# Two-layer trunk combining block-sparse attention with chunked gated linear attention

A Trainium2 kernel in Tile, and a series of changes to it. Each change is traced through the code, then its result is given.

Each of two layers normalises 512 rows, transposes them into `hT`, projects them with packed weights, runs a gated linear attention and a three-branch attention, and closes with an output projection and a residual. Most weights stream from HBM through `raw` and are split into a high part and a residual, so that three matmuls in PSUM, as in `split3`, form each product. Most projections are generators in `queue`, which `fill` and `need` advance between the attention steps, so the tensor engine has work while the other engines compute softmax terms. Attention weights of the `ks` and `kw` branches are block-transposed into `T`, stored to `dr` in DRAM and loaded back as `PT`. The tensor engine keeps the written order through `manual_schedule`; slots of the tagged pools and tracked dependencies order everything else.

## The inputs

The reference program's inputs, by name, type and shape:

~~~text
x: float32 [1, 512, 1024]
g_pre: float32 [2, 1024]
w_in: float32 [2, 1024, 5416]
cmp_pos_k: float32 [2, 32, 64]
cmp_w1_k: float32 [2, 32, 64, 128]
cmp_w2_k: float32 [2, 128, 64]
cmp_pos_v: float32 [2, 32, 64]
cmp_w1_v: float32 [2, 32, 64, 128]
cmp_w2_v: float32 [2, 128, 64]
gla_w_a: float32 [2, 16, 256]
gla_b_a: float32 [2, 256]
gla_g_norm: float32 [2, 128]
w_up_nsa: float32 [2, 512, 1024]
w_up_gla: float32 [2, 512, 1024]
w_out: float32 [2, 1024, 1024]
g_post: float32 [2, 1024]
~~~

## The kernel

This version passes the check below.

~~~python
from contextlib import ExitStack
import numpy as np
import concourse.bass as bass
import concourse.tile as tile
from concourse import mybir
from concourse._compat import with_exitstack
F32 = mybir.dt.float32
F32R = mybir.dt.float32r
BF = mybir.dt.bfloat16
I32 = mybir.dt.int32
AF = mybir.ActivationFunctionType
OP = mybir.AluOpType
X = mybir.AxisListType.X
PSUM = bass.MemoryType.PSUM
L, S, D = 2, 512, 1024
KT = D // 128
ST = S // 128
NEG = -1e30
EPS = 1e-6
Q0, KC0, VC0, KS0, VS0, KW0, VW0, NG0, NZ0 = 0, 512, 640, 768, 896, 1024, 1152, 1280, 1304
GQ0, GK0, GV0, GA0, GR0, MG0 = 1816, 2072, 2328, 2840, 2856, 3368
def _pair_cols(base):
    return [np.concatenate([base + p * 64 + np.arange(64), base + (p + 4) * 64 + np.arange(64)])
            for p in range(4)]
def _plan():
    c = [("A0", 888), ("A1", 888), ("A2", 592)]
    c += [(f"gv{i}", 1024) for i in range(4)]
    c += [(n, 1024) for n in ("gq0", "gk0", "gq1", "gk1", "kc", "vc", "gr0", "w1k0", "w1k1", "w1v0",
                              "w1v1", "ks", "kw", "q0", "gr1", "gr2", "gr3", "q1", "nz0", "q2", "nz1", "q3",
                              "nz2", "nz3")]
    for f in range(8):
        c += [(f"mgg{f}", 1024), (f"ug{f}", 512)]
    for f in range(8):
        c += [(f"mgn{f}", 1024), (f"un{f}", 512)]
        if f >= 2:
            c += [(f"wo{f - 2}", 1024)]
    c += [(f"wo{k}", 1024) for k in (6, 7)]
    off, o = {}, 0
    for n, w in c:
        off[n] = (o, w)
        o += w
    return c, off, o
PLAN, OFF, WTOT = _plan()
ORDER = [n for n, _ in PLAN]
FILL = [(1.6, 1.6, 1.6, 1.6), (1.0, 0.7, 0.9, 1.0), (1.2, 1.0, 1.0, 1.0), (1.5, 1.2, 1.5, 1.8), (1.3, 1.0, 1.0, 1.0)]
SP_POSK, SP_POSV, SP_W2K, SP_W2V, SP_BA, SP_GN, SP_TOT = 0, 32, 64, 128, 192, 194, 195
@with_exitstack
def trunk(ctx, tc, x, wpk, sp, gvec, cs, wa, out):
    nc = tc.nc
    sb = {}
    def pool(name, bufs):
        sb[name] = ctx.enter_context(tc.tile_pool(name=name, bufs=bufs))
    pool("const", 1)
    pool("hT", 4)
    pool("hl", 6)
    pool("oT", 16)
    pool("g", 12)
    pool("a", 18)
    pool("raw", 3)
    pool("p", 8)
    pool("T", 1)
    pool("PT", 2)
    pool("th", 2)
    pool("sm", 4)
    psp = {n: ctx.enter_context(tc.tile_pool(name="ps_" + n, bufs=b, space=PSUM))
           for n, b in (("mm", 3), ("s", 2), ("t", 2), ("o", 1))}
    dram = ctx.enter_context(tc.tile_pool(name="dram", bufs=1, space=bass.MemoryType.DRAM))
    cnt = [0]
    def new(pl, shape=(128, 512), dt=F32, tag=None, bufs=None):
        cnt[0] += 1
        kw = {} if bufs is None else {"bufs": bufs}
        return sb[pl].tile(list(shape), dt, tag=tag or pl, name=f"{tag or pl}_{cnt[0]}", **kw)
    def ps(tag):
        cnt[0] += 1
        return psp[tag].tile([128, 512], F32, tag=tag, name=f"ps_{tag}_{cnt[0]}")
    def const(shape, dt, name):
        return sb["const"].tile(list(shape), dt, tag=name, name=name)
    mm, tp = nc.tensor.matmul, nc.tensor.transpose
    V, A, G = nc.vector, nc.scalar, nc.gpsimd
    dma = nc.sync.dma_start
    ident = const((128, 128), F32, "ident")
    G.memset(ident, 1.0)
    G.affine_select(out=ident, in_=ident, compare_op=OP.is_equal, fill=0.0, base=0,
                    pattern=[[-1, 128]], channel_multiplier=1)
    mhalf = const((128, 16), F32, "mhalf")
    G.memset(mhalf, -0.5)
    x1 = dram.tile([S, D], F32, name="x1")
    SEQ = [(l, n) for l in range(L) for n in ORDER]
    POS = {k: i for i, k in enumerate(SEQ)}
    ready = {}
    issued = [0]
    def load(i):
        l, n = SEQ[i]
        off, w = OFF[n]
        src = wpk[l][:, off:off + w]
        if n.startswith("w1"):
            t = [new("a"), new("a")]
            for h in range(2):
                dma(t[h], src[:, h * 512:(h + 1) * 512])
            ready[l, n] = t
            return
        r = new("raw", (128, 1024))
        dma(r[:, :w], src)
        if n.startswith("wo") or n in ("gv0", "gv3", "gq0", "gk0"):
            pl = "a" if n < "wo4" and n > "wo" else "oT"
            parts = []
            for h in range(2):
                H, Lo = new(pl, dt=F32R), new(pl, dt=F32R)
                rr = r[:, h * 512:(h + 1) * 512]
                A.copy(H, rr)
                V.tensor_sub(Lo, rr, H.bitcast(F32))
                parts.append((H, Lo))
            ready[l, n] = parts
            return
        H, Lo = new("hl", (128, 1024), F32R), new("hl", (128, 1024), F32R)
        A.copy(H[:, :w], r[:, :w])
        (G if i == 1 else V).tensor_tensor(Lo[:, :w], r[:, :w], H[:, :w].bitcast(F32), op=OP.subtract)
        ready[l, n] = (H, Lo)
    def issue(i):
        while issued[0] <= min(i, len(SEQ) - 1):
            load(issued[0])
            issued[0] += 1
    def get(l, n, ahead=2):
        issue(POS[l, n] + ahead)
        return ready.pop((l, n))
    def split3(o, w, h, first, last):
        mm(o, w[0], h[0], start=first, stop=False)
        mm(o, w[0], h[1], start=False, stop=False)
        mm(o, w[1], h[0], start=False, stop=last)
    def fm(l, n, hT, then):
        w = get(l, n)
        o = ps("mm")
        for k in range(KT):
            if type(w) is list:
                wk = [t[:, k % 4 * 128:(k % 4 + 1) * 128] for t in w[k // 4]]
            else:
                wk = [t[:, k * 128:(k + 1) * 128] for t in w]
            split3(o, wk, hT(k), k == 0, k == KT - 1)
            if k == KT - 1:
                then(o)
            yield 0.64
    def rsqrt_mean(ssum, n, width, scale=1.0):
        ms = new("sm", (128, 4), tag="ms")
        V.tensor_scalar(ms[:, :n], ssum, 1.0 / width / scale ** 2, EPS / scale ** 2, op0=OP.mult, op1=OP.add)
        r = new("sm", (128, 4), tag="rs")
        G.tensor_tensor(r[:, :n], ms[:, :n], mhalf[:, :n], op=OP.pow)
        return r
    def load_rows(l, which):
        t = [new("p") for _ in range(2)]
        for h in range(2):
            dma(t[h], gvec[l, which, h * 512:(h + 1) * 512].partition_broadcast(128))
        return t
    def norm_rows(xh, gpre):
        q2 = new("sm", (128, 2), tag="q2")
        xn = [new("p") for _ in range(2)]
        A.activation(xn[0], xh[0], AF.Square, accum_out=q2[:, 0:1])
        V.scalar_tensor_tensor(xn[1], xh[1], 1.0, xh[1], op0=OP.mult, op1=OP.mult, accum_out=q2[:, 1:2])
        qs = new("sm", (128, 1), tag="qs")
        V.tensor_add(qs, q2[:, 0:1], q2[:, 1:2])
        rs = rsqrt_mean(qs, 1, D)
        for h in range(2):
            V.scalar_tensor_tensor(xn[h], xh[h], rs[:, 0:1], gpre[h], op0=OP.mult, op1=OP.mult)
        return xn
    def to_hT(s, xn, HT):
        for h in range(2):
            b = ps("t")
            for j in range(4):
                tp(b[:, j * 128:(j + 1) * 128], xn[h][:, j * 128:(j + 1) * 128], ident)
            b4 = b.rearrange("p (j n) -> p j n", j=4)
            dH = HT[0][h][:, :, s * 128:(s + 1) * 128]
            A.copy(dH, b4)
            V.tensor_sub(HT[1][h][:, :, s * 128:(s + 1) * 128], b4, dH.bitcast(F32))
    def new_hT():
        return [[new("hT", (128, 4, 512), F32R) for _ in range(2)] for _ in range(2)]
    def load_x(src, s, pl="p"):
        xh = [new(pl) for _ in range(2)]
        for h in range(2):
            dma(xh[h], src[s * 128:(s + 1) * 128, h * 512:(h + 1) * 512])
        return xh
    ctx.enter_context(tc.manual_schedule(engines={mybir.EngineType.PE}))
    HT = new_hT()
    xh = load_x(x, 0, "g")
    issue(POS[0, "A0"])
    gpre = load_rows(0, 0)
    xn = norm_rows(xh, gpre)
    def masks():
        tmp = new("g")
        ident_b = const((128, 128), BF, "ident_b")
        V.tensor_copy(ident_b, ident)
        cmask = const((128, 512), BF, "cmask")
        G.memset(tmp, 0.0)
        G.affine_select(out=tmp[:, 384:512], in_=tmp[:, 384:512], compare_op=OP.is_ge, fill=-NEG, base=0,
                        pattern=[[-1, 128]], channel_multiplier=1)
        V.tensor_copy(cmask, tmp)
        pmask = const((128, 4, 2, 32), BF, "pmask")
        t4 = tmp[:, 0:256].rearrange("p (i g j) -> p i g j", i=4, g=2)
        G.affine_select(out=t4, in_=t4, compare_op=OP.is_ge, fill=-NEG, base=-31,
                        pattern=[[128, 4], [0, 2], [-16, 32]], channel_multiplier=1)
        V.tensor_copy(pmask, t4)
        valid = const((128, 1), F32, "valid")
        G.memset(valid, 1.0)
        G.affine_select(out=valid, in_=valid, compare_op=OP.is_ge, fill=0.0, base=-31,
                        pattern=[[0, 1]], channel_multiplier=1)
        gmask = const((128, 128), I32, "gmask")
        G.memset(gmask, 1)
        G.affine_select(out=gmask, in_=gmask, compare_op=OP.is_ge, fill=0, base=0,
                        pattern=[[1, 128]], channel_multiplier=-1)
        G.memset(gmask[0:64, 64:128], 0)
        zero = new("g")[:, 0:128]
        G.memset(zero, 0.0)
        kbd = const((128, 64), F32, "kbd")
        G.memset(kbd, 0.0)
        vbd = [const((128, 128), F32R, f"vbd{i}") for i in range(2)]
        for t in vbd:
            V.tensor_copy(t, zero)
        hidk = const((128, 2, 32), F32, "hidk")
        G.memset(hidk, 0.0)
        hidv = const((128, 2, 32), F32, "hidv")
        G.memset(hidv, 0.0)
        cst = const((128, 2, 512), F32, "cst")
        dma(cst, cs)
        cos, sin = cst[:, 0], cst[:, 1]
        return ident_b, cmask, pmask, valid, gmask, kbd, vbd, hidk, hidv, cos, sin
    late = []
    for l in range(L):
        HTl = HT
        def hT(k):
            return HTl[0][k // 4][:, k % 4], HTl[1][k // 4][:, k % 4]
        def hTs(k, s):
            a, b = hT(k)
            return a[:, s * 128:(s + 1) * 128], b[:, s * 128:(s + 1) * 128]
        spt = new("const", (128, SP_TOT), tag="spt")
        dma(spt, sp[l])
        queue, done = [], set()
        def put(name, gen):
            queue.append((name, gen))
        credit = [0.0]
        def fill(us):
            credit[0] += us
            while credit[0] > 0.3 and queue:
                credit[0] -= step(*queue[0])
        def step(name, gen):
            try:
                return next(gen)
            except StopIteration:
                queue.pop(0)
                done.add(name)
                return 0.0
        def need(name):
            while name not in done:
                step(*queue[0])
        vsw = [new("a", (128, 2, 256)) for _ in range(2)]
        gt = new("sm", (128, 4, 24), tag="gt", bufs=1)
        ga = new("sm", (128, 4, 16), tag="ga", bufs=1)
        def proj_A(s, between=None):
            o = ps("mm")
            for k in range(KT):
                if k == 4 and between:
                    between()
                sl = slice((k % 3) * 296, (k % 3) * 296 + 296)
                w = ready[l, f"A{k // 3}"]
                split3(o[:, :296], hTs(k, s), (w[0][:, sl], w[1][:, sl]), k == 0, k == KT - 1)
            V.tensor_copy(ga[:, s], o[:, 280:296])
            A.activation(gt[:, s], o[:, 256:280], AF.Tanh, scale=0.5)
            A.copy(vsw[s // 2][:, s % 2], o[:, 0:256])
        gv = []
        def proj_gv(s):
            o = ps("mm")
            for k in range(KT):
                w = wgv[k // 2]
                if type(w) is list:
                    w = w[k % 2]
                else:
                    w = [t[:, (k % 2) * 512:(k % 2) * 512 + 512] for t in w]
                split3(o, hTs(k, s), w, k == 0, k == KT - 1)
            t = new("g")
            A.copy(t, o)
            gv.append(t)
        if l == 0:
            to_hT(0, xn, HT)
            issue(POS[0, "A1"])
            xn1 = norm_rows(load_x(x, 1, "g"), gpre)
            issue(POS[0, "A2"])
            for s in range(ST):
                if s + 1 < ST:
                    xn = xn1 if s == 0 else norm_rows(load_x(x, s + 1, "g"), gpre)
                    proj_A(s, lambda: to_hT(s + 1, xn, HT))
                else:
                    proj_A(s)
            ident_b, cmask, pmask, valid, gmask, kbd, vbd, hidk, hidv, cos, sin = masks()
        else:
            issue(POS[l, "A2"])
            for s in range(ST):
                proj_A(s, late.pop() if s == ST - 2 else None)
        for i in range(3):
            ready.pop((l, f"A{i}"))
        wgv = [get(l, f"gv{i}", ahead=3 - i) for i in range(4)]
        wa_f, wa_s, gaT = new("p"), new("p", dt=F32R), new("p", dt=F32R)
        zz = new("p")
        G.memset(zz, 0.0)
        dma(wa_f[0:16, 0:256], wa[l])
        A.copy(gaT[0:96], zz[0:96])
        A.copy(wa_s[0:96, 0:256], zz[0:96, 0:256])
        A.copy(wa_s[0:16, 0:256], wa_f[0:16, 0:256])
        A.copy(wa_s[64:80, 0:256], wa_f[0:16, 0:256])
        V.tensor_sub(wa_s[32:48, 0:256], wa_f[0:16, 0:256], wa_s[0:16, 0:256].bitcast(F32))
        rmask = new("p")
        G.memset(rmask, 1.0)
        G.memset(rmask[:, 0:512:64], 0.0)
        proj_gv(0)
        b = ps("t")
        for s in range(ST):
            tp(b[0:16, s * 128:(s + 1) * 128], ga[:, s], ident)
        A.copy(gaT[0:16], b[0:16])
        A.copy(gaT[32:48], b[0:16])
        V.tensor_sub(gaT[64:80], b[0:16], gaT[0:16].bitcast(F32))
        V.tensor_scalar(gt, gt, 0.5, 0.5, op0=OP.mult, op1=OP.add)
        proj_gv(1)
        issue(POS[l, "gq0"])
        bc, qg, kg, khT, kh_, dec, e123 = [], [], [], [], [], [], []
        for t in range(2):
            o = ps("s")
            mm(o, wa_s[0:96, t * 128:(t + 1) * 128], gaT[0:96], start=True, stop=True)
            z = new("p")
            A.activation(z, o, AF.Identity, bias=spt[:, SP_BA + t:SP_BA + t + 1])
            e = new("p")
            V.scalar_tensor_tensor(e, z, -1.0, z, op0=OP.mult, op1=OP.min)
            A.activation(e, e, AF.Exp)
            A.activation(e, e, AF.Ln, bias=1.0)
            V.scalar_tensor_tensor(z, z, 0.0, e, op0=OP.min, op1=OP.subtract)
            bt = new("g")
            V.tensor_tensor_scan(bt, rmask, z, 0.0, op0=OP.mult, op1=OP.add)
            bc.append(bt)
            if t == 0:
                issue(POS[l, "gk0"])
        for t in range(2):
            b3 = bc[t].rearrange("p (c n) -> p c n", c=8)
            e1, e2, e3 = new("p"), new("p"), new("p")
            V.tensor_sub(e3.rearrange("p (c n) -> p c n", c=8),
                         b3[:, :, 63:64].to_broadcast([128, 8, 64]), b3)
            A.activation(e1, bc[t], AF.Exp, scale=1.0 / 16)
            A.activation(e2, bc[t], AF.Exp, scale=-1.0 / 16)
            A.activation(e3, e3, AF.Exp, scale=1.0 / 16)
            dc = new("sm", (128, 8), tag="dec")
            V.tensor_copy(dc, e1.rearrange("p (c n) -> p c n", c=8)[:, :, 63])
            dec.append(dc)
            e123.append((e1, e2, e3))
        proj_gv(2)
        proj_gv(3)
        def take_gq(t):
            def f(o):
                q_ = new("g")
                V.scalar_tensor_tensor(q_, o, 0.125, e123[t][0], op0=OP.mult, op1=OP.mult)
                qg.append(q_)
            return f
        def take_gk(t):
            def f(o):
                _, e2, e3 = e123[t]
                V.tensor_mul(e3, o, e3)
                k_ = new("g")
                V.tensor_mul(k_, o, e2)
                kg.append(k_)
            return f
        def swish2(pl, dst, i):
            def f(o):
                th = new("th")
                A.activation(th, o, AF.Tanh, scale=0.5)
                dst[i] = new(pl)
                V.scalar_tensor_tensor(dst[i], th, 1.0, o, op0=OP.add, op1=OP.mult)
            return f
        blk = []
        def take_blk(pos):
            def f(o):
                o = o.rearrange("p (j m two) -> p m j two", m=8, two=2)
                E = [new("a"), new("a")]
                for c in range(2):
                    e4 = E[c].rearrange("p (m g j) -> p m g j", m=8, g=2)
                    G.memset(e4[:, :, :, 31:32], 0.0)
                    for g in range(2):
                        for l2 in range(2):
                            pc = pos + l2 * 16 + c * 8
                            V.tensor_tensor(e4[l2 * 64:(l2 + 1) * 64, :, g, 0:31],
                                            o[g * 64:(g + 1) * 64, :, c:c + 31, l2],
                                            spt[g * 64:(g + 1) * 64, pc:pc + 8].unsqueeze(2).to_broadcast([64, 8, 31]),
                                            op=OP.add)
                blk.append(E)
            return f
        hs_ = []
        def cmp_hidden():
            hp = ps("mm")
            w1 = [[t for i in range(2) for t in get(l, f"w1{n}{i}", ahead=0)] for n in "kv"]
            hs = new("p")
            for m in range(16):
                for i in range(2):
                    mm(hp[i * 64:(i + 1) * 64, 0:128], blk[i][m // 8][:, m % 8 * 64:(m % 8 + 1) * 64],
                       w1[i][m // 4][:, (m % 4) * 128:(m % 4 + 1) * 128], start=(m == 0), stop=(m == 15),
                       skip_group_check=True)
                if m == 15:
                    A.activation(hs[:, 0:128], hp[:, 0:128], AF.Tanh, scale=0.5)
                    V.scalar_tensor_tensor(hs[:, 128:256], hs[:, 0:128], 1.0, hp[:, 0:128], op0=OP.add, op1=OP.mult)
                if m % 2:
                    yield 0.5
            hs_.append(hs)
        def cmp_turn():
            hb = ps("t")
            tp(hb[:, 0:128], hs_[0][:, 128:256], ident)
            for i, hid in enumerate((hidk, hidv)):
                A.mul(hid, hb[:, i * 64:(i + 1) * 64].rearrange("p (g j) -> p g j", g=2), 0.5)
            yield 0.1
        def cmp_out():
            c = ps("o")
            c2 = c[:, 64:128]
            for g in range(2):
                mm(c[g * 64:(g + 1) * 64, 0:32], spt[:, SP_W2K:SP_W2K + 64], hidk[:, g], start=True, stop=True)
            mm(c2[0:64], hidv.rearrange("p g j -> p (g j)"), spt[:, SP_W2V:SP_W2V + 64], start=True, stop=True)
            for g in range(2):
                A.copy(kbd[g * 64:(g + 1) * 64, g * 32:g * 32 + 31], c[g * 64:(g + 1) * 64, 0:31])
                rg, cg = slice(g * 32, (g + 1) * 32), slice(g * 64, (g + 1) * 64)
                for i in range(2):
                    r2 = slice(i * 64 + g * 32, i * 64 + (g + 1) * 32)
                    A.copy(vbd[0][r2, cg], c2[rg, 0:64])
                for i in range(2):
                    r2 = slice(i * 64 + g * 32, i * 64 + (g + 1) * 32)
                    V.tensor_sub(vbd[1][r2, cg], c2[rg, 0:64], vbd[0][rg, cg].bitcast(F32))
            yield 0.5
        def rope(src):
            sw = new("p")
            for i in range(4):
                j = i ^ 1
                dma(sw[i * 32:(i + 1) * 32], src[j * 32:(j + 1) * 32])
            V.tensor_mul(sw, sw, sin)
            r_ = new("p")
            G.tensor_tensor(r_, src, cos, op=OP.mult)
            V.tensor_add(r_, r_, sw)
            return r_
        keys = []
        first = [new("a", (128, 2, 2, 128), F32R) for _ in range(2)]
        def take_keys(o):
            kf = new("p")
            A.copy(kf, o)
            kr = rope(kf)
            kk = []
            for g in range(2):
                kh, kl = new("a", dt=F32R), new("a", dt=F32R)
                src = kr[g * 64:(g + 1) * 64]
                A.copy(kh[0:64], src)
                A.copy(kh[64:128], src)
                V.tensor_sub(kl[g * 64:(g + 1) * 64], src, kh[g * 64:(g + 1) * 64].bitcast(F32))
                G.tensor_copy(first[g][:, 0, len(keys)], kh[:, 0:128])
                G.tensor_copy(first[g][g * 64:(g + 1) * 64, 1, len(keys)], kl[g * 64:(g + 1) * 64, 0:128])
                kk.append((kh, kl))
            keys.append(kk)
        PR = [[None, None, None, None] for _ in range(4)]
        def take_q(p):
            def f(o):
                qn = new("a")
                A.mul(qn, o, -0.125)
                qr = rope(qn)
                qst = []
                for g in range(2):
                    q_ = new("a", dt=F32R)
                    src = qr[g * 64:(g + 1) * 64]
                    A.copy(q_[g * 64:(g + 1) * 64], src)
                    V.tensor_sub(q_[(1 - g) * 64:(2 - g) * 64], src, q_[g * 64:(g + 1) * 64].bitcast(F32))
                    qst.append(q_)
                PR[p][0:2] = qn, qst
            return f
        grs = [None] * 4
        oTg = [None] * 4
        osb = []
        def turn_gla(h):
            t, r = h // 2, h % 2
            bk = ps("t")
            for s in range(ST):
                i = s // 2 * 2 + r
                tp(bk[:, s * 128:(s + 1) * 128],
                   osb[i][:, (t * 2 + s % 2) * 128:(t * 2 + s % 2 + 1) * 128], ident)
            f_ = new("p")
            V.scalar_tensor_tensor(f_, bk, spt[:, SP_GN:SP_GN + 1], grs[h], op0=OP.mult, op1=OP.mult)
            H, Lo = new("oT", dt=F32R), new("oT", dt=F32R)
            A.copy(H, f_)
            V.tensor_sub(Lo, f_, H.bitcast(F32))
            oTg[h] = (H, Lo)
            yield 0.43
        def up(f, gate, wn, src, then):
            th = []
            def sig(o):
                th.append(new("th"))
                A.activation(th[0], o, AF.Tanh, scale=0.5)
            yield from fm(l, f"{gate}{f}", hT, sig)
            w = get(l, f"{wn}{f}")
            u = ps("mm")
            for k in range(4):
                sl = slice(k * 128, (k + 1) * 128)
                split3(u, (w[0][:, sl], w[1][:, sl]), src[k], k == 0, k == 3)
                if k == 3:
                    then(th[0], u)
                yield 0.64
        y2 = []
        def take_ug(th, u):
            t_ = new("g")
            V.scalar_tensor_tensor(t_, th, 1.0, u, op0=OP.add, op1=OP.mult)
            y2.append(t_)
        def F(n, then):
            put(n, fm(l, n, hT, then))
        for t in range(2):
            F(f"gq{t}", take_gq(t))
            F(f"gk{t}", take_gk(t))
        F("kc", take_blk(SP_POSK))
        F("vc", take_blk(SP_POSV))
        F("gr0", swish2("oT", grs, 0))
        put("hid", cmp_hidden())
        F("ks", take_keys)
        put("turn", cmp_turn())
        F("kw", take_keys)
        put("cmp", cmp_out())
        F("q0", take_q(0))
        for h in range(4):
            if h < 3:
                F(f"gr{h + 1}", swish2("oT", grs, h + 1))
            put(f"og{h}", turn_gla(h))
        for h in range(4):
            if h < 3:
                F(f"q{h + 1}", take_q(h + 1))
            F(f"nz{h}", (lambda p: lambda o: swish2("oT", PR[p], 2)(o))(h))
        for f in range(8):
            put(f"ug{f}", up(f, "mgg", "ug", oTg, take_ug))
        def khat_turn(t):
            bk = ps("t")
            for s in range(ST):
                tp(bk[:, s * 128:(s + 1) * 128], e123[t][2][:, s * 128:(s + 1) * 128], ident)
            kt_ = new("g")
            A.copy(kt_, bk)
            khT.append(kt_)
        st = []
        def states(t):
            ub = [ps("s"), ps("s")]
            for n in range(7):
                rows = slice((n % 2) * 64, (n % 2) * 64 + 64)
                s = n // 2
                for r in range(2):
                    h = 2 * t + r
                    mm(ub[n % 2][r * 64:(r + 1) * 64, s * 128:(s + 1) * 128],
                       khT[t][rows, s * 128 + r * 64:s * 128 + (r + 1) * 64],
                       gv[s][rows, h * 128:(h + 1) * 128], start=True, stop=True)
            both = new("PT", (128, 2, 4, 128), tag="PT1")
            stt = [both[:, 0], both[:, 1]]
            st.append(stt)
            for n in range(1, 8):
                u = ub[(n - 1) % 2][:, ((n - 1) // 2) * 128:((n - 1) // 2 + 1) * 128]
                d_ = stt[n // 4][:, n % 4]
                if n == 1:
                    V.tensor_copy(d_, u)
                else:
                    V.scalar_tensor_tensor(d_, stt[(n - 1) // 4][:, (n - 1) % 4], dec[t][:, n - 1:n], u,
                                           op0=OP.mult, op1=OP.add)
        am = {}
        def intra(t):
            o = [ps("s"), ps("s")]
            for s in range(ST):
                sl = slice(s * 128, (s + 1) * 128)
                for r in range(2):
                    rr = slice(r * 64, (r + 1) * 64)
                    mm(o[r][:, sl], kg[t][rr, sl], qg[t][rr, sl], start=True, stop=True)
            for r in range(2):
                a_ = new("p")
                G.memset(a_, 0.0)
                V.copy_predicated(a_.rearrange("p (s n) -> p s n", s=4),
                                  gmask[:, None, :].to_broadcast([128, 4, 128]),
                                  o[r].rearrange("p (s n) -> p s n", s=4))
                am[r, t] = a_
        def gla_out(sp_):
            o = [ps("t"), ps("t")]
            parts = [(t, s) for t in range(2) for s in (2 * sp_, 2 * sp_ + 1)]
            for r in range(2):
                for n, (t, s) in enumerate(parts):
                    h = 2 * t + r
                    mm(o[r][:, n * 128:(n + 1) * 128], am[r, t][:, s * 128:(s + 1) * 128],
                       gv[s][:, h * 128:(h + 1) * 128], start=(n == 0), stop=False, skip_group_check=True)
            for n, (t, s) in enumerate(parts):
                for r in range(2):
                    for c in range(2):
                        m = 2 * s + c
                        if m:
                            mm(o[r][c * 64:(c + 1) * 64, n * 128:(n + 1) * 128],
                               qg[t][r * 64:(r + 1) * 64, m * 64:(m + 1) * 64],
                               st[t][m // 4][r * 64:(r + 1) * 64, m % 4], start=False, stop=True,
                               skip_group_check=True)
            for r in range(2):
                osb.append(gla_norm(o[r]))
        def gla_norm(o):
            ob = new("p")
            A.copy(ob, o)
            sq = new("p")
            A.activation(sq, o, AF.Square)
            ssq = new("sm", (128, 4), tag="ssq")
            V.tensor_reduce(ssq, sq.rearrange("p (a n) -> p a n", a=4), axis=X, op=OP.add)
            rs = rsqrt_mean(ssq, 4, 128, 0.5)
            o3 = ob.rearrange("p (a n) -> p a n", a=4)
            V.tensor_mul(o3, o3, rs[:, 0:4].unsqueeze(2).to_broadcast([128, 4, 128]))
            return ob
        need("gk0")
        fill(2.5)
        khat_turn(0)
        need("gk1")
        fill(2.0)
        states(0)
        fill(1.0)
        khat_turn(1)
        fill(2.5)
        intra(0)
        fill(2.5)
        states(1)
        fill(2.5)
        intra(1)
        fill(2.0)
        for sp_ in range(2):
            gla_out(sp_)
            fill(4.0)
        need("og3")
        oTn = [None] * 4
        def cmp_steps(p):
            qn = PR[p][0]
            c = ps("s")[:, 0:256]
            mm(c, ident_b, pmask.rearrange("p i g j -> p (i g j)"), start=True, stop=False,
               skip_group_check=True)
            for i in range(4):
                mm(c[:, i * 64:(i + 1) * 64], qn[:, i * 128:(i + 1) * 128], kbd, start=False, stop=True,
                   skip_group_check=True)
            c3 = c.rearrange("p (a j) -> p a j", j=32)
            mx = new("sm", (128, 8), tag="mx8")
            V.tensor_reduce(mx, c3, axis=X, op=OP.min)
            pc = new("g")
            pc3 = pc[:, 0:256].rearrange("p (a j) -> p a j", j=32)
            V.tensor_sub(pc3, mx.unsqueeze(2).to_broadcast([128, 8, 32]), c3)
            A.activation(pc[:, 0:256], pc[:, 0:256], AF.Exp)
            sm = new("sm", (128, 8), tag="sm8")
            V.tensor_reduce(sm, pc3, axis=X, op=OP.add)
            rc = new("sm", (128, 4, 2), tag="rc8")
            V.reciprocal(sm, sm)
            V.tensor_mul(rc, gt[:, :, 3 * p:3 * p + 13:12], sm.rearrange("p (i g) -> p i g", g=2))
            V.tensor_scalar(rc[:, 0], rc[:, 0], valid, None, op0=OP.mult)
            V.tensor_mul(pc3, pc3, rc.rearrange("p i g -> p (i g)").unsqueeze(2).to_broadcast([128, 8, 32]))
            yield
            bk = ps("t")
            for i in range(4):
                tp(bk[0:64, i * 128:(i + 1) * 128], pc[:, i * 64:(i + 1) * 64], ident)
            pcT = new("p", dt=F32R)
            A.copy(pcT[0:64], bk[0:64])
            V.tensor_sub(pcT[64:128], bk[0:64], pcT[0:64].bitcast(F32))
            yield
            acc = PR[p][3] = ps("o")
            mm(acc, vbd[0], pcT, start=True, stop=False, skip_group_check=True)
            mm(acc, vbd[1], pcT, start=False, stop=False, skip_group_check=True)
            yield
        PT, TT, held = {}, {}, {}
        def turn(p, br, i, pps):
            ip, n = i // 2, i + 1
            r = (4 * ip + 3) * 64
            if i % 2 == 0:
                TT[p, br] = new("T", (128, 4, r), tag=f"T{ip}")
            T = TT[p, br]
            t = T[:, :, (i % 2) * i * 64:((i % 2) * i + n) * 64].rearrange("p b (j g q) -> p b j g q", j=n, g=2)
            for g in range(2):
                V.transpose(t[:, :, :, g], pps[g][:, :n * 128].rearrange("p (j b q) -> p b j q", j=n, b=4))
            if i % 2:
                cnt[0] += 1
                dr = dram.tile([128, 4, r], F32, tag=f"tp{ip}", name=f"tp_{cnt[0]}", bufs=2)
                dma(dr, T)
                W = PT[p, br, ip] = new("PT", (128, 4, r), tag=f"PT{ip}")
                for b in range(4):
                    dma(W[b * 32:(b + 1) * 32], dr[:, b].rearrange("(a k) r -> k a r", a=4))
        def scores(p, i, brs):
            w = (i + 1) * 128
            ww = w * len(brs)
            both = len(brs) > 1
            o = [ps("s"), ps("s")]
            for n in range(2):
                for g in range(2):
                    rows = slice(g * 64, (g + 1) * 64) if n else slice(0, 128)
                    kn = first[g][rows, n].rearrange("p b n -> p (b n)") if both else keys[brs[0]][g][n][rows, :w]
                    mm(o[g][:, :ww], PR[p][1][g][rows, i * 128:(i + 1) * 128], kn, start=(n == 0), stop=(n == 1),
                       skip_group_check=True)
            pps = [weigh(p, g, i, brs, o[g]) for g in range(2)]
            turn(p, brs[0], i, [t[0] for t in pps])
            if both:
                held[p] = [t[1] for t in pps]
        def weigh(p, g, i, brs, o):
            h, w = p + 4 * g, (i + 1) * 128
            out = []
            for n, br in enumerate(brs):
                ob = o[:, n * w:(n + 1) * w]
                sx = new("sm", (128, 4), tag="sx", bufs=8)
                pp = new("g")
                V.tensor_tensor_reduce(pp[:, :w], ob, cmask[:, 512 - w:512], 1.0, -3 * NEG,
                                       OP.add, OP.min, sx[:, 0:1])
                A.activation(pp[:, :w], pp[:, :w], AF.Exp, bias=sx[:, 0:1], scale=-1.0,
                             accum_out=sx[:, 1:2])
                V.reciprocal(sx[:, 2:3], sx[:, 1:2])
                V.tensor_scalar(pp[:, :w], pp[:, :w], sx[:, 2:3],
                                gt[:, i, h * 3 + 1 + br:h * 3 + 2 + br], op0=OP.mult, op1=OP.mult)
                out.append(pp)
            return out
        def attn_steps(p, ip, br):
            for i in (2 * ip, 2 * ip + 1):
                if i or not br:
                    scores(p, i, (br,) if i else (0, 1))
                else:
                    turn(p, br, i, held.pop(p))
                yield
            acc, W = PR[p][3], PT[p, br, ip]
            i0 = 2 * ip
            for j in range(i0 + 2):
                for g in range(2):
                    c0 = br * 128 + g * 64
                    if j <= i0:
                        m = W[:, :, :2 * (i0 + 1) * 64].rearrange("p a (i j g q) -> p i a j g q", i=2, g=2, q=32)
                        m, w = m[:, :, :, j, g], 256
                    else:
                        m, w = W[:, :, (2 * j) * 64 + g * 32:(2 * j) * 64 + g * 32 + 32], 128
                    mm(acc[g * 64:(g + 1) * 64, (i0 + 2) * 128 - w:(i0 + 2) * 128],
                       vsw[j // 2][:, j % 2, c0:c0 + 64], m,
                       start=False, stop=(br == 1 and j == i0 + 1), skip_group_check=True)
            if ip == 1 and br == 1:
                f_ = new("p")
                V.scalar_tensor_tensor(f_, acc, 0.5, PR[p][2], op0=OP.mult, op1=OP.mult)
                H, Lo = new("oT", dt=F32R), new("oT", dt=F32R)
                A.copy(H, f_)
                G.tensor_tensor(Lo, f_, H.bitcast(F32), op=OP.subtract)
                oTn[p] = (H, Lo)
            yield
        steps = []
        for p in range(4):
            steps.append((p, cmp_steps, ()))
            steps += [(p, attn_steps, (ip, br)) for ip in range(2) for br in range(2)]
        live = [f(p, *a) for p, f, a in steps]
        def go(n):
            if 0 <= n < len(steps):
                next(live[n])
        for n in range(len(steps) + 3):
            m = n % 5
            f4 = FILL[m]
            if n < len(steps):
                if m == 0:
                    need(f"q{steps[n][0]}")
                if m == 4:
                    need(f"nz{steps[n][0]}")
            go(n)
            if m == 2:
                go(n - 4)
                go(n - 3)
            fill(f4[0])
            if m == 1:
                go(n - 1)
            fill(f4[1])
            if m != 0:
                go(n)
                fill(f4[2])
            if m == 2:
                go(n - 2)
            if m == 4:
                go(n - 3)
                go(n - 2)
            fill(f4[3])
        need("ug7")
        yT = []
        def take_un(f):
            def g(th, u):
                t_ = new("p")
                V.scalar_tensor_tensor(t_, th, 1.0, u, op0=OP.add, op1=OP.mult)
                G.tensor_tensor(t_, t_, y2[f], op=OP.add)
                if f < 3:
                    both = new("PT", (128, 2, 512), F32R, tag="PT1") if f < 2 else new("T", (128, 2, 512), F32R, tag="T1")
                    H, Lo = both[:, 0], both[:, 1]
                else:
                    H, Lo = new("g", dt=F32R), new("g", dt=F32R)
                A.mul(H, t_, 0.5)
                V.scalar_tensor_tensor(Lo, t_, 0.5, H.bitcast(F32), op0=OP.mult, op1=OP.subtract)
                yT.append((H, Lo))
            return g
        for f in range(8):
            put(f"un{f}", up(f, "mgn", "un", oTn, take_un(f)))
        need("un7")
        src = x if l == 0 else x1
        dst = x1 if l + 1 < L else out
        gpost = load_rows(l, 1)
        if l + 1 < L:
            gpre = load_rows(l + 1, 0)
            HT = new_hT()
        wo = [get(l, f"wo{k}", ahead=0) for k in range(8)]
        for s in range(ST):
            xh = load_x(src, s)
            last = l == L - 1 and s == ST - 1
            pieces = [(0, 0, 512), (1, 0, 256), (1, 256, 512)] if last else [(0, 0, 512), (1, 0, 512)]
            o = [ps("s" if s % 2 and n < 2 else "mm") for n in range(len(pieces))]
            q2 = new("sm", (128, 3), tag="q3")
            tt = [new("p") for _ in range(2)]
            for ns in [[n] for n in range(3)] if last else [[0, 1]]:
                for k in range(KT):
                    yy = [t[:, s * 128:(s + 1) * 128] for t in yT[k]]
                    for n, (h, c0, c1) in [(n, pieces[n]) for n in ns]:
                        mm(o[n][:, :c1 - c0], yy[0], wo[k][h][0][:, c0:c1], start=(k == 0), stop=False)
                        mm(o[n][:, :c1 - c0], yy[0], wo[k][h][1][:, c0:c1], start=False, stop=False)
                    for n, (h, c0, c1) in [(n, pieces[n]) for n in ns]:
                        mm(o[n][:, :c1 - c0], yy[1], wo[k][h][0][:, c0:c1], start=False, stop=(k == KT - 1))
                for n, (h, c0, c1) in [(n, pieces[n]) for n in ns]:
                    sq = new("p")
                    A.activation(sq[:, c0:c1], o[n][:, :c1 - c0], AF.Square, accum_out=q2[:, n:n + 1])
                    V.tensor_mul(tt[h][:, c0:c1], o[n][:, :c1 - c0], gpost[h][:, c0:c1])
            qs = new("sm", (128, 1), tag="qs")
            V.tensor_reduce(qs, q2[:, :len(pieces)], axis=X, op=OP.add)
            rs = rsqrt_mean(qs, 1, D)
            for h, c0, c1 in pieces:
                V.scalar_tensor_tensor(xh[h][:, c0:c1], tt[h][:, c0:c1], rs[:, 0:1], xh[h][:, c0:c1],
                                       op0=OP.mult, op1=OP.add)
                dma(dst[s * 128:(s + 1) * 128, h * 512 + c0:h * 512 + c1], xh[h][:, c0:c1])
            if l + 1 < L:
                if late:
                    late.pop()()
                xn = norm_rows(xh, gpre)
                late.append(lambda s=s, xn=xn, HT=HT: to_hT(s, xn, HT))
_INS = ["x", "wpk", "sp", "gvec", "cs", "wa"]
def _layout(inp):
    f = {k: np.asarray(v) for k, v in inp.items()}
    w = f["w_in"]
    def fmaj(m):
        return m.reshape(m.shape[0] // 128, 128, m.shape[1]).transpose(1, 0, 2).reshape(128, -1)
    wpk = np.empty((L, 128, WTOT), f["x"].dtype)
    qc, nzc = _pair_cols(Q0), _pair_cols(NZ0)
    up_rows = np.concatenate(_pair_cols(0))
    acols = np.concatenate([VS0 + np.arange(128), VW0 + np.arange(128), NG0 + np.arange(24), GA0 + np.arange(16)])
    ar = np.arange(128)
    for l in range(L):
        for n, (o, wd) in OFF.items():
            i = int(n[-1]) if n[-1].isdigit() else 0
            b = n.rstrip("0123456789")
            if b in ("gq", "gk", "gr", "mgg", "mgn"):
                base = {"gq": GQ0, "gk": GK0, "gr": GR0, "mgg": MG0 + D, "mgn": MG0}[b]
                m = fmaj(w[l][:, base + i * 128 + ar])
            elif b in ("kc", "vc", "ks", "kw"):
                m = fmaj(w[l][:, {"kc": KC0, "vc": VC0, "ks": KS0, "kw": KW0}[b] + ar])
            elif b == "q":
                m = fmaj(w[l][:, qc[i]])
            elif b == "nz":
                m = fmaj(w[l][:, nzc[i]])
            elif b == "gv":
                m = fmaj(w[l][i * 256:(i + 1) * 256, GV0:GV0 + 512])
            elif b == "A":
                m = fmaj(w[l][i * 384:(i + 1) * 384][:, acols])
            elif n[:3] in ("w1k", "w1v"):
                m = f["cmp_w1_" + n[2]][l].reshape(16, 128, 128).transpose(1, 0, 2)[:, i * 8:(i + 1) * 8].reshape(128, -1)
            elif b == "un":
                m = fmaj(f["w_up_nsa"][l][up_rows][:, i * 128:(i + 1) * 128])
            elif b == "ug":
                m = fmaj(f["w_up_gla"][l][:, i * 128:(i + 1) * 128])
            else:
                m = f["w_out"][l][i * 128:(i + 1) * 128]
            wpk[l][:, o:o + wd] = m
    sp = np.zeros((L, 128, SP_TOT), f["x"].dtype)
    for l in range(L):
        for o, n in ((SP_POSK, "cmp_pos_k"), (SP_POSV, "cmp_pos_v")):
            t = f[n][l].reshape(16, 2, 64).transpose(2, 1, 0).reshape(64, 32)
            sp[l][:, o:o + 32] = np.concatenate([t, t])
        sp[l][:, SP_W2K:SP_W2K + 64] = f["cmp_w2_k"][l]
        sp[l][:, SP_W2V:SP_W2V + 64] = f["cmp_w2_v"][l]
        sp[l][:, SP_BA:SP_BA + 2] = f["gla_b_a"][l].reshape(2, 128).T
        sp[l][:, SP_GN] = f["gla_g_norm"][l]
    gvec = np.stack([f["g_pre"], f["g_post"]], 1)
    inv = (10000.0 ** (-np.arange(0, 64, 2) / 64)).astype(np.float32)
    ang = np.arange(S, dtype=np.float32)[:, None] * inv[None, :]
    c, s = np.cos(ang).T, np.sin(ang).T
    cs = np.stack([np.concatenate([c, c, c, c]), np.concatenate([-s, s, -s, s])], 1).astype(np.float32)
    return {"x": f["x"].reshape(S, D), "wpk": wpk, "sp": sp, "gvec": gvec, "cs": cs, "wa": f["gla_w_a"]}
def kernel(**inputs):
    import concourse.bacc as _bacc
    from concourse.bass_utils import run_bass_kernel_spmd as _run
    arrays = {k: np.ascontiguousarray(v) for k, v in _layout(inputs).items()}
    nc = _bacc.Bacc("TRN2", target_bir_lowering=False, num_devices=1, dynamic_dma_scratch_size=1024)
    args = [nc.dram_tensor(n, arrays[n].shape, mybir.dt.from_np(arrays[n].dtype), kind="ExternalInput").ap()
            for n in _INS]
    o = nc.dram_tensor("out", (S, D), F32, kind="ExternalOutput").ap()
    with tile.TileContext(nc) as tc:
        trunk(tc, *args, o)
    r = _run(nc, [arrays], core_ids=[0])
    return r.results[0]["out"].reshape(1, S, D)
~~~

## The check

Each version is built for the chip and then run in the instruction-level simulator with its race detector on. The run must end, and the outputs must be finite and agree with the reference within bounds. A version can fail by a data race (a PSUM bank conflict among them), a semaphore race, a deadlock, NaN or inf, wrong values, a read of memory that it has not written, or a refusal by the build. The simulator fills memory that was never written with NaN and refuses most reads of bytes that still belong to an earlier tile. Tile gives a tile its slot at its first write; tiles of one tag take their slots in the order in which the code first writes them, while other ready work may be reordered; a deadlock over slots is found when the kernel is built.

## Change 1, to the kernel above

~~~diff
--- before.py
+++ after.py
@@ -57,7 +57,7 @@
     pool("g", 12)
     pool("a", 18)
     pool("raw", 3)
-    pool("p", 8)
+    pool("p", 7)
     pool("T", 1)
     pool("PT", 2)
     pool("th", 2)
@@ -653,7 +653,7 @@
             mm(acc, vbd[0], pcT, start=True, stop=False, skip_group_check=True)
             mm(acc, vbd[1], pcT, start=False, stop=False, skip_group_check=True)
             yield
-        PT, TT, held = {}, {}, {}
+        PT, TT = {}, {}
         def turn(p, br, i, pps):
             ip, n = i // 2, i + 1
             r = (4 * ip + 3) * 64
@@ -682,9 +682,8 @@
                     mm(o[g][:, :ww], PR[p][1][g][rows, i * 128:(i + 1) * 128], kn, start=(n == 0), stop=(n == 1),
                        skip_group_check=True)
             pps = [weigh(p, g, i, brs, o[g]) for g in range(2)]
-            turn(p, brs[0], i, [t[0] for t in pps])
-            if both:
-                held[p] = [t[1] for t in pps]
+            for n, br in enumerate(brs):
+                turn(p, br, i, [t[n] for t in pps])
         def weigh(p, g, i, brs, o):
             h, w = p + 4 * g, (i + 1) * 128
             out = []
@@ -705,8 +704,6 @@
             for i in (2 * ip, 2 * ip + 1):
                 if i or not br:
                     scores(p, i, (br,) if i else (0, 1))
-                else:
-                    turn(p, br, i, held.pop(p))
                 yield
             acc, W = PR[p][3], PT[p, br, ip]
             i0 = 2 * ip
~~~

The change cuts the `p` pool from eight slots to seven, drops `held`, and has `scores` call `turn` for both branches as soon as block 0 is weighed. Two things are to be checked: whether the second branch's `T0` tile can get the single slot without blocking the work that frees it, and whether seven `p` slots suffice while `gpost`, `gpre`, `xh`, `tt` and `sq` are in use.

`TT[p, 0]` takes the one `T0` slot, and the first `V.transpose` into `TT[p, 1]` waits. The slot comes free when `dma(dr, T)` of `turn(p, 0, 1)` has read its tile. That call is made in `scores(p, 1, (0,))`, which reads nothing of `TT[p, 1]`, and only PE has a fixed order, so this work passes the waiting transposes. The slot turns over.

At the end of layer 0, `gpost` and `gpre` hold four `p` slots and `xh` of `s` = 0 two. The next first writes are `sq` of piece 0, `tt[0]`, `sq` of piece 1, `tt[1]`. The first `sq` takes the seventh slot, leaves after its activation, and `tt[0]` takes it. Seven of seven are held.

`xh` and `tt[0]` wait for the residual `V.scalar_tensor_tensor`, which needs `rs`, hence `qs`, hence column 1 of `q2`. The activation into the second `sq` writes that column. `gpost` is still due for `tt[1]`, and `gpre` for `norm_rows`. The circle is closed; `wo4` to `wo7` keep all sixteen `oT` slots, so the next layer's loads stop as well.

Verdict: it deadlocks.

Result: the version deadlocked.

~~~text
DeadlockException: Deadlock detected!
Tile oT_923_4244 (needed by I-4246, InstTensorCopy from kernel.py::110) is waiting for a slot of tag 'oT' of pool 'oT' (bufs=16); all of that tag's slots are held by oT_779_3550, oT_780_3551, oT_781_3554, oT_782_3555, oT_796_3619, oT_797_3620, oT_798_3623, oT_799_3624, oT_803_3656, oT_804_3657, oT_805_3660, oT_806_3661, oT_820_3698, oT_821_3699, oT_822_3702, oT_823_3703.
Tile raw_933_4264 (needed by I-4265, InstDMACopy from kernel.py::103) is waiting for a slot of tag 'raw' of pool 'raw' (bufs=3); all of that tag's slots are held by raw_922_4242, raw_927_4252, raw_930_4258.
[cut]
~~~

## Change 2, to the kernel above

~~~diff
--- before.py
+++ after.py
@@ -445,9 +445,10 @@
                 src = kr[g * 64:(g + 1) * 64]
                 A.copy(kh[0:64], src)
                 A.copy(kh[64:128], src)
-                V.tensor_sub(kl[g * 64:(g + 1) * 64], src, kh[g * 64:(g + 1) * 64].bitcast(F32))
+                for r in range(2):
+                    V.tensor_sub(kl[r * 64:(r + 1) * 64], src, kh[g * 64:(g + 1) * 64].bitcast(F32))
                 G.tensor_copy(first[g][:, 0, len(keys)], kh[:, 0:128])
-                G.tensor_copy(first[g][g * 64:(g + 1) * 64, 1, len(keys)], kl[g * 64:(g + 1) * 64, 0:128])
+                G.tensor_copy(first[g][:, 1, len(keys)], kl[:, 0:128])
                 kk.append((kh, kl))
             keys.append(kk)
         PR = [[None, None, None, None] for _ in range(4)]
~~~

The change writes the key residual into both 64-row halves of `kl` and copies all 128 rows of it into `first[g][:, 1]`. Two things are to be checked: whether each `V.tensor_sub` pairs the rows of `src` and `kh` that belong to group `g`, and whether the rows that `scores` reads from `kl` and `first` keep the values it needs.

`src` is `kr[g * 64:(g + 1) * 64]`. Two `A.copy` calls put its rounded value into both halves of `kh`. For `r` = 0 and `r` = 1 the subtraction takes this `src` and `kh[g * 64:(g + 1) * 64]`; only the output half moves. Both inputs start at partition `g * 64`. The page "VectorE: DVE Perf Modes" of the Trainium skill ties its hang to an instruction whose two SBUF inputs start in different quadrants, and neither subtraction is one. The rows pair correctly.

With `n` = 1, `scores` reads only rows `g * 64:(g + 1) * 64` of `kl` or `first[g]`. The pass `r` = `g` writes that half of `kl` with `src` minus its rounded copy, the value needed; the other pass writes the opposite half and overlaps nothing. The wider `G.tensor_copy` reads 128 rows, all written by the two passes, into index 0 for `ks` and 1 for `kw`. With `n` = 0, `scores` reads `kh` or its copy in `first[g][:, 0]`, which are untouched. No tile is added, so every pool's slot demand stays the same.

Verdict: it passes the check.

Result: the version passed the check.

## Change 3, to the kernel above

This one passes the check and is taken as given; a later change starts from it.

~~~diff
--- before.py
+++ after.py
@@ -653,7 +653,7 @@
             mm(acc, vbd[0], pcT, start=True, stop=False, skip_group_check=True)
             mm(acc, vbd[1], pcT, start=False, stop=False, skip_group_check=True)
             yield
-        PT, TT, held = {}, {}, {}
+        PT, TT, held, back, nsc = {}, {}, {}, [], [0]
         def turn(p, br, i, pps):
             ip, n = i // 2, i + 1
             r = (4 * ip + 3) * 64
~~~

## Change 4, on top of change 3

~~~diff
--- before.py
+++ after.py
@@ -653,7 +653,7 @@
             mm(acc, vbd[0], pcT, start=True, stop=False, skip_group_check=True)
             mm(acc, vbd[1], pcT, start=False, stop=False, skip_group_check=True)
             yield
-        PT, TT, held, back, nsc = {}, {}, {}, [], [0]
+        PT, TT = {}, {}
         def turn(p, br, i, pps):
             ip, n = i // 2, i + 1
             r = (4 * ip + 3) * 64
@@ -682,9 +682,8 @@
                     mm(o[g][:, :ww], PR[p][1][g][rows, i * 128:(i + 1) * 128], kn, start=(n == 0), stop=(n == 1),
                        skip_group_check=True)
             pps = [weigh(p, g, i, brs, o[g]) for g in range(2)]
-            turn(p, brs[0], i, [t[0] for t in pps])
-            if both:
-                held[p] = [t[1] for t in pps]
+            for n, br in enumerate(brs):
+                turn(p, br, i, [t[n] for t in pps])
         def weigh(p, g, i, brs, o):
             h, w = p + 4 * g, (i + 1) * 128
             out = []
@@ -705,8 +704,6 @@
             for i in (2 * ip, 2 * ip + 1):
                 if i or not br:
                     scores(p, i, (br,) if i else (0, 1))
-                else:
-                    turn(p, br, i, held.pop(p))
                 yield
             acc, W = PR[p][3], PT[p, br, ip]
             i0 = 2 * ip
~~~

The change removes `held`, `back` and `nsc`, and has `scores` call `turn` for both branches right after block 0 is weighed. Two things are to be checked: whether the first branch's `T0` tile can be finished and freed while the second branch's tile waits for the one slot, and whether the `g` slots suffice while the second branch's `pp` tiles await their transposes.

`scores(p, 0, (0, 1))` first writes `TT[p, 0]`; the transposes into `TT[p, 1]` then wait for the one `T0` slot. It is freed by `dma(dr, T)` of `turn(p, 0, 1)`, which needs the `pp` tiles of `scores(p, 1, (0,))`. Those need PSUM from `s`, and `weigh` releases both earlier `o` tiles without any transpose into `TT[p, 1]`. `manual_schedule` names only PE, so ready Vector work can pass the waiting transposes. PE needs `PT[p, 1, 0]` only in the third part of `attn_steps(p, 0, 1)`, at `m == 4`. The slot is freed without help from the waiting tile.

In this loop `g` holds `y2`, `pc` and `pp`. `y2` takes at most 8 of 12 slots, and the second branch's waiting `pp` tiles take 2. `pc` leaves through the `tp` calls of the second `cmp_steps` part, which stand before `scores(p, 1, (0,))` on PE. Two slots remain for that call's two `pp` tiles. Within block 0 itself, first-branch `pp` tiles leave by their transposes into `TT[p, 0]`, independent of the second branch. The slots suffice.

Verdict: it passes the check.

Result: the version passed the check.

## Change 5, to the kernel above

~~~diff
--- before.py
+++ after.py
@@ -658,7 +658,7 @@
             ip, n = i // 2, i + 1
             r = (4 * ip + 3) * 64
             if i % 2 == 0:
-                TT[p, br] = new("T", (128, 4, r), tag=f"T{ip}")
+                TT[p, br] = new("T", (128, 4, r), tag=f"T{ip}", bufs=2 - ip)
             T = TT[p, br]
             t = T[:, :, (i % 2) * i * 64:((i % 2) * i + n) * 64].rearrange("p b (j g q) -> p b j g q", j=n, g=2)
             for g in range(2):
~~~

The change gives tag `T0` two slots and keeps tag `T1` at one, through `bufs=2 - ip` in `turn`. Two things are to be checked: whether the pools together still fit in each SBUF partition with the second `T0` slot, and whether each `T0` slot is reused only after the `dr` store of its earlier tile has read it.

For `ip` = 0, `r` is 192, so a `T0` tile takes 4 × 192 × 4 = 3072 bytes per partition; for `ip` = 1, `r` is 448 and `T1` takes 7 KiB. With `bufs=2 - ip` pool `T` needs 2 × 3 + 7 = 13 KiB. The other pools, in KiB: `const` 9.375, `hT` 32, `hl` 24, `oT` 32, `g` 24, `a` 36, `raw` 12, `p` 16, `PT` 20, `th` 4. Together with `T` that is 222.375.

`sm` is opened last. Its ten four-slot tags at 32 bytes a tile, `gt` at 384, `ga` at 256 and eight `sx` tiles at 32 make 2176 bytes, or 2.125 KiB. The sum is 224.5 KiB. The page "SBUF — State Buffer" of the Trainium skill gives 224 KiB active per partition, less DMA scratch. Even before scratch, 1.625 KiB remain for `sm`.

A `T0` slot is released only after every access of its tile, `dma(dr, T)` included, so reuse is ordered. It never comes to that: `sm` has no room and the build stops.

Verdict: the build refuses it.

Result: the version was refused by the build.

~~~text
ValueError: Not enough space for pool "sm" with 2.125 kb per partition, max_allocated=0 in MemoryType.SB. There was 0.46875 kb per partition left
  Pool allocated at kernel.py:52
  line 883, in kernel: trunk(tc, *args, o)
~~~

## Change 6, on top of change 4

~~~diff
--- before.py
+++ after.py
@@ -658,7 +658,7 @@
             ip, n = i // 2, i + 1
             r = (4 * ip + 3) * 64
             if i % 2 == 0:
-                TT[p, br] = new("T", (128, 4, r), tag=f"T{ip}")
+                TT[p, br] = new("T", (128, 4, r), tag=f"T{ip}", bufs=2 - ip)
             T = TT[p, br]
             t = T[:, :, (i % 2) * i * 64:((i % 2) * i + n) * 64].rearrange("p b (j g q) -> p b j g q", j=n, g=2)
             for g in range(2):
~~~

The change gives tag `T0` two slots and leaves `T1` with one, in the version where `scores` turns both branches of block 0 at once. Two things are to be checked: whether both branches' `T0` tiles keep their contents until their `dr` stores have read them, and whether SBUF has room in each partition for the second `T0` slot beside all the other pools.

In each head, `turn(p, 0, 0, ...)` and `turn(p, 1, 0, ...)` first write `TT[p, 0]` and `TT[p, 1]`. With two `T0` slots each has its own, so neither waits for the other. The next head's `TT[p + 1, 0]` needs the slot of `TT[p, 0]`, which is released only once all its accesses are over, the last being `dma(dr, T)` at `i` = 1. The contents last long enough.

One `T0` tile is 4 × 192 fp32 values, 3 KiB per partition, and a `T1` tile 4 × 448, 7 KiB. Pool `T` therefore grows from 10 to 13 KiB. Beside it stand `const` 9.375, `hT` 32, `hl` 24, `oT` 32, `g` 24, `a` 36, `raw` 12, `p` 16, `PT` 20 and `th` 4: 222.375 KiB in all.

`sm` comes last and needs 2.125 KiB, bringing the total to 224.5. A partition has 224 KiB active, by the page "SBUF — State Buffer" of the Trainium skill, and the DMA scratch, `dynamic_dma_scratch_size=1024`, comes out of that. `sm` cannot be placed, and the build refuses the kernel.

Verdict: the build refuses it.

Result: the version was refused by the build.

~~~text
ValueError: Not enough space for pool "sm" with 2.125 kb per partition, max_allocated=0 in MemoryType.SB. There was 0.46875 kb per partition left
  Pool allocated at kernel.py:52
  line 880, in kernel: trunk(tc, *args, o)
~~~
